# A change to a kernel

A Trainium2 kernel in raw Bass. Each change is traced through the code before it is run; then its result is given, and at the end why.

## The inputs

From the reference program:

~~~python
D_MODEL = 2048
BATCH = 1
SEQ = 512
DEPTH = 1
CTX_LEN = 256
GRID_W = 64
EPS = 1e-6
MIX_W = D_MODEL
HY_W = D_MODEL // 4
MLA_HEADS = 8
MLA_DN = 128
MLA_DR = 64
MLA_DV = 128
MLA_W = MLA_HEADS * MLA_DV
Q_RANK = D_MODEL // 4
KV_RANK = D_MODEL // 8
POOL_W = D_MODEL // 4
POOL_WINDOWS = (2, 4, 8, 16)
N_POOL_GROUPS = len(POOL_WINDOWS)
POOL_GROUP = POOL_W // N_POOL_GROUPS
SHORT_CONV = 3
FILTER_EMB = 33
FILTER_BANDS = (FILTER_EMB - 1) // 2
FILTER_HIDDEN = 64
DECAY_TARGET = 1e-2
FAST_DECAY = 0.3
SLOW_DECAY = 1.5
ROPE_BASE = 10000.0
Q_BLOCK = 128
ATTN_SCALE = (MLA_DN + MLA_DR) ** -0.5
OFF_HY = 0
OFF_HY_G = OFF_HY + 3 * HY_W
OFF_Q = OFF_HY_G + HY_W
OFF_KV = OFF_Q + Q_RANK
OFF_KR = OFF_KV + KV_RANK
OFF_MLA_G = OFF_KR + MLA_DR
OFF_POOL = OFF_MLA_G + MLA_W
OFF_POOL_G = OFF_POOL + POOL_W
N_IN = OFF_POOL_G + POOL_W
kernel_name = "hybrid_hyena_mla_pool_prefix_dit"
~~~

The reference program's inputs, by name, type and shape:

~~~text
x: float32 [1, 512, 2048]
c: float32 [1, 2048]
ctx: float32 [1, 256, 2048]
c_ctx: float32 [2048]
norm_g: float32 [1, 2048]
w_ada: float32 [1, 2048, 6144]
b_ada: float32 [1, 6144]
w_in: float32 [1, 2048, 4928]
hy_conv_w: float32 [1, 3, 1536]
hy_conv_b: float32 [1, 1536]
hf_w1: float32 [1, 33, 64]
hf_b1: float32 [1, 64]
hf_freq: float32 [1, 64]
hf_w2: float32 [1, 64, 64]
hf_b2: float32 [1, 64]
hf_w3: float32 [1, 64, 2048]
hy_bias: float32 [1, 2, 512]
q_norm_g: float32 [1, 512]
w_uq: float32 [1, 512, 1536]
kv_norm_g: float32 [1, 256]
w_ukv: float32 [1, 256, 2048]
w_pool: float32 [1, 4, 128, 128]
pool_scale: float32 [1, 512]
w_out: float32 [1, 2048, 2048]
final_norm_g: float32 [2048]
~~~

## The kernel

This version passes the check below. Parts that the changes do not touch are left out, as marked.

~~~python
import math
from contextlib import ExitStack
import numpy as np
import concourse.bass as bass
from concourse import mybir
F32 = mybir.dt.float32
F32R = mybir.dt.float32r
ALU = mybir.AluOpType
ACT = mybir.ActivationFunctionType
AX = mybir.AxisListType
P = 128
D = 2048
KT = D // P
L = 512
LC = 256
LK = L + LC
EPS = 1e-6
HEADS, DN, DR, DV = 8, 128, 64, 128
# ... lines 19 to 21 left out
P_CW, P_CB, P_HB, P_QG, P_KG, P_PS = 48, 84, 96, 104, 108, 110
N_PAR = 114
T_POOL, T_Q = 13, 17
U_KV = 21 * L
U_COLS = U_KV + 3 * LK
A_TILES = 5
# ... lines 28 to 35 left out
EARLY, LATE = 2, 12
# ... lines 37 to 43 left out
def backbone(nc, mem, t, out):
    U, UG, at = mem["U"], mem["UG"], mem["at"]
    ident, ones, eps = mem["ident"], mem["ones"], mem["eps"]
    with ExitStack() as ctx:
        def alloc(name, cols, dt=F32):
            return ctx.enter_context(nc.sbuf_tensor(name, [P, cols], dt))
        def sem(name):
            return ctx.enter_context(nc.semaphore(name))
        first_in, silu_c = alloc("first_in", 2 * KT + 131 + N_PAR + 2), alloc("silu_c", 2 * KT)
        cond, hf = first_in[:, 0:2 * KT], first_in[:, 2 * KT:2 * KT + 131]
        par, comb = first_in[:, 2 * KT + 131:2 * KT + 131 + N_PAR], first_in[:, 2 * KT + 131 + N_PAR:]
        mod, scale_bias = alloc("mod", 4 * KT), alloc("scale_bias", KT)
        nrm, small, shift_cols = alloc("nrm", 8), alloc("hy_small", 8), alloc("shift_cols", 8)
        psum = ctx.enter_context(nc.psum_tensor("pp", [P, 8, 512], F32))
        ps = [psum[:, i, :] for i in range(8)]
        AW = A_TILES * P
        FREE = 43.75
# ... lines 61 to 63 left out
        TAB, TMP = FREE + 42, FREE + 54
# ... lines 65 to 67 left out
        shift_x, shift_c = at("shift_x", TMP + 0.5, AW), at("shift_c", TMP + 1.75, 3 * P)
# ... lines 69 to 73 left out
        wa_hi, wa_lo = at("wa_hi", 36.5, 2 * AW, F32R), at("wa_lo", 39, 2 * AW, F32R)
# ... lines 75 to 78 left out
        T = at("temps", TMP, 5 * L)
        K = at("spectrum", 8, 8 * L)
# ... lines 81 to 95 left out
        v_hi, v_lo = at("v_hi", FREE + 27, 6 * 256, F32R), at("v_lo", FREE + 30, 6 * 256, F32R)
        pt_hi, pt_lo = at("pt_hi", FREE + 33, 6 * L, F32R), at("pt_lo", TAB + 10, 6 * L, F32R)
# ... lines 98 to 104 stand in the diff
        wo_places = (FREE, FREE + 5, FREE + 10)
        wo_raw = [at(f"wo_raw{i}", p, 2048) for i, p in enumerate(wo_places)]
        wo_low_ = [at(f"wo_lo{i}", p, 2048, F32R) for i, p in enumerate(wo_places)]
        wo_high_ = [at("wo_hi0", 19, 2048, F32R), at("wo_hi1", FREE + 16, 2048, F32R)]
        gate_rows_, gain, y_out = at("gate_rows", 25, D), at("gain", TAB + 10, D), at("y", FREE + 21, 4 * D)
        out_tmp, ss, rs = at("out_tmp", TAB + 14, L), at("row_sums", TAB + 15, 16), at("row_scale", TAB + 15.25, 12)
# ... lines 111 to 114 left out
        def wa_raw(j):
            return (wa_first if j < EARLY else wa_raw_)[:, (j % 2) * AW:(j % 2 + 1) * AW]
        def lane(x, s, n=1024, pitch=1024):
            return x[:, s * pitch:s * pitch + n]
# ... lines 119 to 163 left out
        def prob(s):
            return U[:, s * LK:(s + 1) * LK] if s < 2 else r_kv
        rope_c, rope_s = U[:, 3 * L:4 * L], U[:, 4 * L:5 * L]
        k_swapped, q_swapped = U[:, 9 * L:10 * L], at("q_swapped", FREE + 39, L)
        ta, tb = U[:, 5 * L:6 * L], U[:, 6 * L:7 * L]
# ... lines 169 to 174 stand in the diff
            return U[:, U_KV + i * LK:U_KV + (i + 1) * LK]
        k_rope = U[:, U_KV + 2 * LK:U_KV + 3 * LK]
# ... lines 177 to 184 left out
        def q_square(i):
            return (U[:, 0:L], U[:, L:2 * L], U[:, 2 * L:3 * L], ta)[i]
# ... lines 187 to 189 left out
        wa_in = [sem(f"wa_in{s}") for s in range(2)]
# ... lines 191 to 201 left out
        wa_hi_done, wa_lo_done = sem("wa_hi_done"), sem("wa_lo_done")
# ... lines 203 to 221 left out
        rope_in, wq_in, wk_in, wv_in = sem("rope_in"), sem("query_w_in"), sem("key_w_in"), sem("value_w_in")
        nsq_done, nsum_done, sum_mm = sem("norm_sq_done"), sem("norm_sum_done"), sem("norm_sum_mm")
        swap_in, gate_cut = sem("swap_in"), sem("gate_cut")
        kr_done, kr_cut = sem("kr_done"), sem("kr_cut")
        nrm_done, nrm_hi, nrm_lo = sem("nrm_done_a"), sem("nrm_hi"), sem("nrm_lo")
        wh_hi, wh_lo = sem("wh_hi_done"), sem("wh_lo_done")
# ... lines 228 to 234 stand in the diff
        pool_done, pool_mm, pool_out = sem("pool_done"), sem("pool_mm"), sem("pool_out")
        rope_step, st_max, st_rec = sem("dve_step_a"), sem("st_max"), sem("st_rec")
        xr_in = sem("x_rows_and_gain_in")
        wo_in = [sem(f"wo_in{s}") for s in range(3)]
        mix_hi, mix_lo, gate_out = sem("mix_hi"), sem("mix_lo"), sem("gate_out")
# ... lines 240 to 246 stand in the diff
            else:
# ... lines 248 to 255 left out
        def chunk_done(eng, n):
            if n % 4 == 3:
                eng.wait_ge(tile_mm, 2 * (n // 4) + 2)
            else:
                eng.wait_ge(mmc_done, 3 * (n // 4) + n % 4 + 1)
        block = ctx.enter_context(nc.Block())
        @block.sync
        def _(eng):
# ... lines 264 to 273 left out
            def load_ada(b):
                if b >= 3:
                    eng.wait_ge(ada_mm, b - 2)
                dst, src = (ada[b % 3][:, 0:2048], t["w_scale"][b]) if b < EARLY else (ada[b % 3][:], t["w_ada"][b - EARLY])
                eng.dma_start(dst, src).then_inc(ada_in[b % 3], 16)
            def load_wa(j):
                if j >= 2:
# ... lines 281 to 287 stand in the diff
            eng.dma_start(UG[:, 0:L], t["xT"][:, 0:L]).then_inc(first_x_in, 16)
# ... lines 289 to 301 left out
            def swap_rows(dst, src):
                eng.dma_start(dst[0::2, :], src[1::2, :]).then_inc(swap_in, 16)
# ... lines 304 to 310 stand in the diff
                    chunk_done(eng, n - KW)
                eng.dma_start(lane(wb_raw, n % KW), t["wb"][n, :, :]).then_inc(wb_in[n % KW], 16)
# ... lines 313 to 326 left out
            for n in range(KW, 4 * B_GROUPS):
# ... lines 328 to 344 left out
                if slot == TC[0] + 9:
                    eng.wait_ge(g_sum, 8)
                    load_decay(5)
# ... lines 348 to 354 stand in the diff
                    if k >= 2:
# ... lines 356 to 358 left out
                    eng.dma_start(gate_raw[:, (k % 2) * 2048:(k % 2 + 1) * 2048], t["w_gate"][k, :, :]).then_inc(gate_in[k % 2], 16)
# ... lines 360 to 365 stand in the diff
            def load(p, part, signal):
                eng.dma_start(head_raw[:, part[0]:part[1]], t["w_heads"][p, :, part[0]:part[1]]).then_inc(signal, 16)
            chunk_done(eng, 64)
            load(0, WQ, wq_in)
# ... lines 370 to 375 stand in the diff
                eng.wait_ge(wh_lo, 3 * p - 1)
# ... lines 377 to 379 left out
                eng.wait_ge(wh_lo, 3 * p - 0)
# ... lines 381 to 399 left out
            for i in range(4):
                eng.wait_ge(fin_done, 2 * i + (1 if i == 3 else 2))
                a, b = 1024, 1536 if i == 3 else D
                eng.dma_start(out[i * P:(i + 1) * P, a:b], y_out[:, i * D + a:i * D + b]).then_inc(stored, 16)
                if i < 3:
# ... lines 405 to 411 stand in the diff
        @block.gpsimd
        def _(eng):
            steps = [0]
            def link(ins):
                steps[0] += 1
                ins.then_inc(pool_step, 1)
                eng.wait_ge(pool_step, steps[0])
            for j in range(KT):
                s = j % 2
# ... lines 421 to 427 stand in the diff
                    a, b = squares[:, 0:L], squares[:, L:2 * L]
                    if l == 0:
                        if o:
                            eng.wait_ge(norm_mm, 1)
                        eng.tensor_tensor(total, a, b, ALU.add).then_inc(sq_sum, 1)
                    else:
# ... lines 434 to 440 stand in the diff
                x = U[:, (T_POOL + g) * L:(T_POOL + g + 1) * L]
# ... lines 442 to 451 left out
                link(eng.tensor_tensor(s[:, 0:8], s[:, 0:8], edge[:, 16 * g:16 * g + 8], ALU.mult))
                link(eng.tensor_tensor(s[:, L - 8:L], s[:, L - 8:L], edge[:, 16 * g + 8:16 * g + 16], ALU.mult))
# ... lines 454 to 459 stand in the diff
                    n = 4 * b + tok
# ... lines 461 to 470 stand in the diff
            eng.dma_start(mem["ident"][:], t["ident"]).then_inc(ident_in, 16)
# ... lines 472 to 521 left out
            def rows_of_w(j):
# ... lines 523 to 529 stand in the diff
            eng.wait_ge(const, 3)
            eng.activation(spread[:].rearrange("p (k r) -> p k r", r=32)[:, :, 0:2],
                           silu_c[:].rearrange("p (k r) -> p k r", r=2), ACT.Copy).then_inc(silu_done, 1)
# ... lines 533 to 688 left out
            def query_squares():
                eng.wait_ge(nrm_done, 2)
                eng.wait_ge(kr_done, 1)
                for i in range(4):
                    eng.wait_ge(ev_done, 23 + i)
                    eng.activation(q_square(i), q_t(i), ACT.Square).then_inc(nsq_done, 1)
            def query_root():
                eng.wait_ge(sum_mm, 5)
# ... lines 697 to 702 stand in the diff
            def query_high():
                for i in range(4):
                    eng.wait_ge(nrm_done, i + 3)
                    eng.activation(qn_hi[:, i * L:(i + 1) * L], q_t(i), ACT.Copy).then_inc(nrm_hi, 1)
# ... lines 707 to 729 left out
            def value_tiles(p, b):
                eng.wait_ge(v_mm, 3 * p + b + 1)
                eng.activation(v_hi[:, b * L:(b + 1) * L], ps[6 if b == 1 else 7][:], ACT.Copy).then_inc(v_hi_done, 1)
# ... lines 733 to 758 left out
            def mixed(k):
# ... lines 760 to 762 left out
                if k == 4:
# ... lines 764 to 769 stand in the diff
            def wo_high(n):
                eng.wait_ge(wo_in[n % 3], 16 * (n // 3) + 16)
                if n >= 2:
# ... lines 773 to 778 stand in the diff
# ... lines 779 to 792 left out
            for n in range(4 * B_GROUPS):
# ... lines 794 to 826 left out
                if n == TC[1] + 6:
# ... lines 828 to 845 stand in the diff
# ... lines 846 to 880 left out
            for n in range(34):
# ... lines 882 to 887 left out
                if not ahead:
# ... lines 889 to 895 stand in the diff
# ... lines 896 to 933 left out
            for tok in range(4):
                row_squares(3, tok)
                eng.wait_ge(osq_done, 13 + tok)
                eng.wait_ge(row_sum, 1 + tok)
                eng.activation(rs[:, 3 * tok + 1:3 * tok + 2], ss[:, 4 * tok + 3:4 * tok + 4], ACT.Sqrt, bias=rs[:, 3 * tok:3 * tok + 1],
# ... lines 939 to 945 stand in the diff
            eng.dma_start(out[3 * P:4 * P, 0:L], y_out[:, 3 * D:3 * D + L]).then_inc(stored, 16)
            eng.wait_ge(fin_done, 8)
            eng.dma_start(out[3 * P:4 * P, 1536:D], y_out[:, 3 * D + 1536:4 * D]).then_inc(stored, 16)
        @block.vector
        def _(eng):
            steps = [0]
            def link(ins):
                steps[0] += 1
                ins.then_inc(step, 1)
                eng.wait_ge(step, steps[0])
# ... lines 956 to 967 left out
            def first_context(j):
# ... lines 969 to 971 left out
                eng.scalar_tensor_tensor(out=lane(c_lo, s, LC, LC), in0=c_tile(j), scalar=m[:, 3:4], in1=lane(c_hi, s, LC, LC),
                                         op0=ALU.mult, op1=ALU.subtract).then_inc(a_lo_done, 1)
            def shifted(j):
# ... lines 975 to 986 stand in the diff
# ... lines 987 to 1216 left out
            def context_sum():
                eng.wait_ge(nsq_done, 2)
# ... lines 1219 to 1238 stand in the diff
                link(eng.tensor_tensor(q_square(2), q_square(2), q_square(3), ALU.add))
                eng.tensor_tensor(q_square(0), q_square(0), q_square(2), ALU.add).then_inc(nsum_done, 1)
            def query_norm():
                for i in range(4):
# ... lines 1243 to 1254 stand in the diff
            def query_low():
                for i in range(4):
                    eng.wait_ge(nrm_hi, i + 3)
                    eng.tensor_tensor(qn_lo[:, i * L:(i + 1) * L], q_t(i), qn_hi[:, i * L:(i + 1) * L], ALU.subtract).then_inc(nrm_lo, 1)
# ... lines 1259 to 1282 left out
            def value_tiles(p, b):
                eng.wait_ge(v_hi_done, 3 * p + b + 1)
                eng.tensor_tensor(v_lo[:, b * L:(b + 1) * L], ps[6 if b == 1 else 7][:], v_hi[:, b * L:(b + 1) * L],
                                  ALU.subtract).then_inc(v_lo_done, 1)
            def rope_cos(p):
                eng.wait_ge(qr_copy, p + 1)
                if p:
# ... lines 1290 to 1301 stand in the diff
                eng.wait_ge(qr_hi, h + 1)
                r, o = (slice(64, P), slice(0, 64)) if h % 2 else (slice(0, 64), slice(64, P))
                q = qr[:, (h % 2) * L:(h % 2 + 1) * L]
                eng.tensor_tensor(q[o, :], tb[r, :], q[r, :], ALU.subtract).then_inc(qr_lo, 1)
# ... lines 1306 to 1317 left out
            def low(n):
                eng.wait_ge(pt_hi_done, n + 1)
                o = (n % 4) * P
                lo, hi = (z[:].rearrange("p (k q) -> p k q", k=6)[:, :, o:o + P] for z in (pt_lo, pt_hi))
                eng.tensor_tensor(lo, psum[:, 4:6, :].rearrange("p a b -> p (a b)")[:, 0:LK].rearrange("p (k q) -> p k q", k=6),
                                  hi, ALU.subtract).then_inc(pt_lo_done, 1)
# ... lines 1324 to 1327 left out
            def pooled(g):
                eng.wait_ge(pool_mm, g + 1)
                x = UG[:, (12 + g) * L:(13 + g) * L]
                eng.scalar_tensor_tensor(out=x, in0=ps[7][:], scalar=par[:, P_PS + g:P_PS + g + 1], in1=x,
                                         op0=ALU.mult, op1=ALU.mult).then_inc(pool_out, 1)
# ... lines 1333 to 1338 stand in the diff
            def residual(b, tok):
                n = 4 * b + tok
# ... lines 1341 to 1348 stand in the diff
            normed(1)
# ... lines 1350 to 1353 left out
            for n in range(4 * B_GROUPS):
# ... lines 1355 to 1436 left out
                if n == 65:
# ... lines 1438 to 1463 stand in the diff
                    key_weights(0)
# ... lines 1465 to 1472 left out
            for n in range(34):
# ... lines 1474 to 1482 stand in the diff
                if i == 6:
# ... lines 1484 to 1502 stand in the diff
                    value_tiles(p, 1)
                    value_tiles(p, 2)
# ... lines 1505 to 1528 left out
            wo_low(3)
            eng.wait_ge(gate_out, 1)
# ... lines 1531 to 1536 stand in the diff
            for tok in range(4):
                r = rs[:, 3 * tok:3 * tok + 1]
# ... lines 1539 to 1552 left out
        def _(eng):
            def at_work(n):
                for _ in range(n):
                    eng.matmul(ps[5][:, 0:P], ones[:], ones[:], start=True, stop=True)
            def ada_vectors(b):
                if b:
                    eng.wait_ge(mod_scale, b - (b > LATE))
                if b > EARLY:
                    eng.wait_ge(mod_done, b - EARLY + (EARLY - 1) * (b > LATE))
                eng.wait_ge(ada_in[b % 3], 16 * (b // 3) + 16)
# ... lines 1563 to 1569 stand in the diff
                                    ada[b % 3][:, kk * n:(kk + 1) * n], start=kk < 4, stop=kk >= KT - 4,
# ... lines 1571 to 1577 left out
            def tile(i, j):
                first, last, s = j == 0, j == KT - 1, j % 2
# ... lines 1580 to 1595 stand in the diff
                eng.matmul(ps[7][:, 256:512], ones[:], rstd[:, r * LC:(r + 1) * LC], start=True, stop=True).then_inc(sum_mm, 1)
# ... lines 1597 to 1613 left out
            at_work(4)
# ... lines 1615 to 1620 stand in the diff
                if j:
                    eng.wait_ge(wa_lo_done, j + 1)
# ... lines 1623 to 1685 left out
            def passes(dst, ws, xs, first, last):
                for m, (w, x) in enumerate(((ws[0], xs[0]), (ws[0], xs[1]), (ws[1], xs[0]))):
                    mm = eng.matmul(dst, w, x, start=first and m == 0, stop=last and m == 2)
                return mm
# ... lines 1690 to 1798 left out
            for n in range(4 * B_GROUPS):
                half_chunk(n, 0)
                for o in range(2):
# ... lines 1802 to 1816 left out
                    if n - TC[o] in UNTURNED:
# ... lines 1818 to 1830 stand in the diff
                        inverse(2 * o + 1)
            def both(hi, lo, a, n, rows=slice(None)):
                return hi[rows, a:a + n], lo[rows, a:a + n]
# ... lines 1834 to 1859 left out
            def value_tiles(p, b):
                eng.wait_ge(wh_lo, 3 * p + 3)
                if b == 0:
                    eng.wait_ge(k_lo_done, 4 * p + 4)
                elif b == 1 and p:
                    eng.wait_ge(o_done, 2 * p)
                elif b == 2:
                    eng.wait_ge(v_lo_done, 3 * p + 1)
                for i in range(2):
                    for k in range(2):
                        mm = passes(ps[6 if b == 1 else 7][:, i * 256:(i + 1) * 256], both(kv_hi, kv_lo, k * LK + (2 * b + i) * P, P),
                                    both(wh_hi_, wh_lo_, WV[0] + k * 256, 256), k == 0, k == 1)
                mm.then_inc(v_mm, 1)
            def rope_queries(p):
                eng.wait_ge(wh_lo, 3 * p + 1)
                if p:
                    eng.wait_ge(v_lo_done, 3 * p - 1)
# ... lines 1877 to 1886 stand in the diff
# ... lines 1887 to 1911 left out
            def values(h):
# ... lines 1913 to 1919 left out
                elif h < 6:
                    eng.wait_ge(qr_copy, p + 2)
                for k in range(6):
# ... lines 1923 to 1935 stand in the diff
                hi, lo = wo_high_[n % 2], wo_low_[n % 3]
# ... lines 1937 to 1952 left out
# ... lines 1953 to 1959 stand in the diff
# ... lines 1960 to 1966 left out
                if n in (32, 33):
                    eng.wait_ge(e_done, n - 1)
# ... lines 1969 to 1974 stand in the diff
                    pooled(n - 29)
# ... lines 1976 to 1980 left out
                if i == 0:
# ... lines 1982 to 1988 stand in the diff
                    value_tiles(p, 2)
# ... lines 1990 to 2026 left out
        def at(name, tile, cols, dt=F32):
            return nc.alloc_sbuf_tensor_at(name, [P, cols], dt, offset=base + int(tile * 2048))
        mem["at"], mem["UG"], mem["U"] = at, alloc("UG", KT * L), alloc("U", U_COLS)
        backbone(nc, mem, t, out)
def layout(inputs):
# ... lines 2032 to 2035 left out
    par = np.concatenate([
        cols(b_ada[:D], 16), cols(b_ada[D:2 * D], 16), cols(f["norm_g"][0], 16),
        cols(f["hy_conv_w"][0], 36), cols(f["hy_conv_b"][0], 12), cols(f["hy_bias"][0], 8),
        cols(f["q_norm_g"][0], 4), cols(f["kv_norm_g"][0], 2), cols(f["pool_scale"][0], 4)], axis=1)
    o_hg, o_q, o_kv, o_kr, o_mg, o_pool, o_pg = 1536, 2048, 2560, 2816, 2880, 3904, 4416
# ... lines 2041 to 2052 stand in the diff
    blocks = np.concatenate([ss[:, :, EARLY:LATE], late, ss[:, :, LATE:]], axis=2)
    gate = w_ada[:, 2 * D:]
# ... lines 2055 to 2075 left out
    inv = (f32(10000.0) ** (-np.arange(16, dtype=f32) / f32(16))).astype(f32)
# ... lines 2077 to 2085 stand in the diff
        at = np.concatenate([np.arange(8), np.arange(L - 8, L)])
        edge[g] = 2 * h / (np.minimum(at + h, L) - np.maximum(at - h, 0))
# ... lines 2088 to 2090 left out
    ukv = np.concatenate([ukv[..., 0, :DN], ukv[..., 1, :DN], ukv[..., 0, DN:], ukv[..., 1, DN:]], axis=-1)
    uk, uv = ukv[..., :2 * DN], ukv[..., 2 * DN:]
# ... lines 2093 to 2099 stand in the diff
        "x": np.ascontiguousarray(f["x"][0]), "gain": f["final_norm_g"].reshape(1, D), "b_gate": b_ada[2 * D:].reshape(1, D),
# ... lines 2101 to 2127 left out
~~~

## The check

Each version is built for the chip and then run in the instruction-level simulator with its race detector on. The run must end, and the outputs must be finite and agree with the reference within bounds. A version can fail by a data race, a semaphore race, a deadlock, NaN or inf, wrong values, a read of memory that it has not written, or a refusal by the build. The simulator fills memory that was never written with NaN and refuses most reads of bytes that still belong to an earlier tile.

## Change 1, to the kernel above

~~~diff
--- before.py
+++ after.py
@@ -98,7 +98,7 @@
         qn_hi, qn_lo = at("qn_hi", TAB, 4 * L, F32R), at("qn_lo", 16 + T_Q, 4 * L, F32R)
         kv_hi, kv_lo = at("kv_hi", TAB + 4, 2 * LK, F32R), at("kv_lo", 37, 2 * LK, F32R)
         kr_hi, kr_lo = at("kr_hi", TAB + 7, LK, F32R), (at("kr_lo0", 40, LK, F32R), at("kr_lo1", TAB + 8.5, LK, F32R))
-        wp, swap, edge, st = at("w_pool", TMP + 4, 4 * P), at("swap", 24.5, P), at("edge", 24.75, 64), at("softmax_stats", 24.875, 16)
+        wp, edge, st = at("w_pool", TMP + 4, 4 * P), at("edge", 24.75, 64), at("softmax_stats", 24.875, 16)
         m_lo = at("m_lo", 0, KT * L, F32R)
         m_hi = [at(f"m_hi{k}", p, L, F32R) for k, p in enumerate(
             [TAB + i for i in range(7)] + [FREE + 39, FREE + 40, FREE + 41, FREE + 20, FREE + 9] + [16 + T_Q + i for i in range(4)])]
@@ -169,6 +169,10 @@
         r_kv = U[:, 7 * L:7 * L + LK]
         pads = [U[:, 9 * L + i * 528:9 * L + (i + 1) * 528] for i in range(3)]
         WQ, WK, WV = (0, 1536), (1536, 2048), (2048, 2560)
+        sum_hi, sum_lo = at("sum_hi", 41.5, LK, F32R), at("sum_lo", 16, LK, F32R)
+        pool_hi = [at(f"pool_hi{g}", p, L, F32R) for g, p in enumerate((41.5, 42.5, FREE + 40, FREE + 41))]
+        pool_lo = [at(f"pool_lo{g}", 16 + T_POOL + g, L, F32R) for g in range(4)]
+        wp_hi, wp_lo = at("w_pool_hi", FREE + 4, 4 * P, F32R), at("w_pool_lo", TMP + 4, 4 * P, F32R)
         def q_t(i):
             return U[:, (T_Q + i) * L:(T_Q + i + 1) * L]
         def kv_t(i):
@@ -228,7 +232,7 @@
         q_mm, q_hi_done, q_lo_done = sem("q_mm"), sem("q_hi_done"), sem("q_lo_done")
         k_mm, k_hi_done, k_lo_done = sem("key_mm"), sem("k_hi_done"), sem("k_lo_done")
         v_mm, v_hi_done, v_lo_done = sem("v_mm"), sem("v_hi_done"), sem("v_lo_done")
-        r_mm, qr_copy, qr_mm, qr_sin, qr_rot = (sem(n) for n in ("r_mm", "qr_copy", "qr_mm", "qr_sin", "qr_rot"))
+        r_mm, qr_copy, qr_sin, qr_rot = (sem(n) for n in ("r_mm", "qr_copy", "qr_sin", "qr_rot"))
         qr_hi, qr_lo = sem("qr_hi"), sem("qr_lo")
         s_mm, max_done, e_done, p_done = sem("s_mm"), sem("max_done"), sem("e_done"), sem("p_done")
         t_mm, pt_hi_done, pt_lo_done, pv_mm, o_done = sem("t_mm"), sem("pt_hi_done"), sem("pt_lo_done"), sem("pv_mm"), sem("o_done")
@@ -240,7 +244,7 @@
         wo_hi, wo_lo, wo_mm, mm_done = sem("wo_hi_done"), sem("wo_lo_done"), sem("wo_mm"), sem("wo_bank_mm")
         oscaled, res_done, osq_done, fin_done, stored = (sem("out_scaled"), sem("y_done_o"), sem("sq_done_o"),
                                                                      sem("fin_done"), sem("stored"))
-        row_sum, row_scale, gained, fin_act = sem("row_sum"), sem("row_scale_done"), sem("gained"), sem("fin_act")
+        wo_gated, row_sum, row_scale, gained, fin_act = sem("wo_gated"), sem("row_sum"), sem("row_scale_done"), sem("gained"), sem("fin_act")
         def out_chunk_done(eng, n):
             if n % 4 == 3:
                 eng.wait_ge(mm_done, n + 1)
@@ -281,7 +285,7 @@
                     eng.wait_ge(wa_lo_done, j - 1)
                 if j >= EARLY + 2:
                     eng.wait_ge(row_sums, shifts_of(j - 2))
-                eng.dma_start(wa_raw(j), t["wa"][j, :, :]).then_inc(wa_in[j % 2], 16)
+                eng.dma_start(wa_raw(j)[:, 0:AW - DR], t["wa"][j, :, :]).then_inc(wa_in[j % 2], 16)
             eng.dma_start(ada[0][:, 0:1024], t["w_scale"][0, :, 0:1024]).then_inc(ada_in[0], 16)
             eng.dma_start(ada[0][:, 1024:2048], t["w_scale"][0, :, 1024:2048]).then_inc(hf_in, 16)
             load_wa(0)
@@ -304,7 +308,8 @@
                 eng.dma_start(dst[1::2, :], src[0::2, :]).then_inc(swap_in, 16)
             def swap_queries(p):
                 eng.wait_ge(qr_copy, p + 1)
-                eng.wait_ge(qr_sin, p)
+                if p:
+                    eng.wait_ge(qr_sin, p)
                 swap_rows(q_swapped[:], ta)
             def load_b(n):
                 if n >= KW:
@@ -348,7 +353,7 @@
                     load_decay(6)
                 if slot == 40:
                     eng.wait_ge(y_done, 12)
-                    for dst, name in ((rope_c, "rope_c"), (rope_s, "rope_s"), (swap[:], "swap"), (wp[:], "w_pool"), (edge[:], "edge")):
+                    for dst, name in ((rope_c, "rope_c"), (rope_s, "rope_s"), (wp[:], "w_pool"), (edge[:], "edge")):
                         eng.dma_start(dst, t[name]).then_inc(rope_in, 16)
                 k = slot - GATES + 2
                 if 0 <= k < KT:
@@ -360,6 +365,11 @@
                 if slot == 46:
                     eng.wait_ge(evA_done, 8)
                     swap_rows(k_swapped, k_rope[:, 0:L])
+                if slot == 54:
+                    eng.wait_ge(kr_done, 1)
+                    eng.wait_ge(nrm_done, 2)
+                    eng.dma_start(r_kv[0:64, :], k_rope[64:128, :]).then_inc(swap_in, 16)
+                    eng.dma_start(r_kv[64:128, :], k_rope[0:64, :]).then_inc(swap_in, 16)
                 if slot == 63:
                     eng.wait_ge(pool_done, 4)
                     eng.dma_start(gate_rows_[:], t["b_gate"].to_broadcast([P, D])).then_inc(gate_in[0], 16)
@@ -370,6 +380,7 @@
             load(0, WK, wk_in)
             chunk_done(eng, 65)
             load(0, WV, wv_in)
+            swap_queries(0)
             for p in range(1, 4):
                 eng.wait_ge(wh_lo, 3 * p - 2)
                 load(p, WQ, wq_in)
@@ -405,7 +416,7 @@
                     eng.wait_ge(fin_act, 2 * i + 2)
                     a, b = 0, 1024
                 else:
-                    eng.wait_ge(gained, 13)
+                    eng.wait_ge(fin_act, 8)
                     a, b = L, 2 * L
                 eng.dma_start(out[i * P:(i + 1) * P, a:b], y_out[:, i * D + a:i * D + b]).then_inc(stored, 16)
             eng.wait_ge(stored, 160)
@@ -421,7 +432,9 @@
                 eng.wait_ge(wa_hi_done, j + 1)
                 if j >= 2:
                     eng.wait_ge(mmA_done, j - 1)
-                eng.tensor_tensor(lane(wa_lo, s, AW, AW), wa_raw(j), lane(wa_hi, s, AW, AW), ALU.subtract).then_inc(wa_lo_done, 1)
+                raw, hi = wa_raw(j), lane(wa_hi, s, AW, AW)
+                eng.tensor_tensor(lane(wa_lo, s, 4 * P, AW), raw[:, 0:4 * P], hi[:, 0:4 * P], ALU.subtract)
+                eng.tensor_tensor(hi[:, AW - DR:AW], raw[:, 4 * P:AW - DR], hi[:, 4 * P:AW - DR], ALU.subtract).then_inc(wa_lo_done, 1)
             for o in range(2):
                 for l in range(4):
                     eng.wait_ge(taps_sq, 4 * o + l + 1)
@@ -434,7 +447,15 @@
                         link(eng.tensor_tensor(a, a, b, ALU.add))
                         eng.tensor_tensor(total, total, a, ALU.add).then_inc(sq_sum, 1)
                         eng.wait_ge(sq_sum, 4 * o + l + 1)
-            eng.wait_ge(rope_in, 80)
+            for i, x in enumerate((prob(0), q_square(0))):
+                hi = sum_hi[:, 0:L if i else LK]
+                eng.wait_ge(nsum_done, 3 * i + 1)
+                if i:
+                    eng.wait_ge(sum_mm, 4)
+                eng.tensor_copy(hi, x).then_inc(nsum_done, 1)
+                eng.wait_ge(nsum_done, 3 * i + 2)
+                eng.tensor_tensor(sum_lo[:, 0:L if i else LK], x, hi, ALU.subtract).then_inc(nsum_done, 1)
+            eng.wait_ge(rope_in, 64)
             for g in range(4):
                 eng.wait_ge(ev_done, 27 + g)
                 half = 1 << g
@@ -454,6 +475,15 @@
                 link(eng.tensor_scalar(s, s, 1.0 / (2 * half), 1.0, ALU.mult, ALU.mult))
                 eng.tensor_tensor(x, s, x, ALU.subtract).then_inc(pool_done, 1)
                 eng.wait_ge(pool_done, g + 1)
+            chunk_done(eng, 65)
+            eng.wait_ge(sum_mm, 5)
+            for g in range(4):
+                x = U[:, (T_POOL + g) * L:(T_POOL + g + 1) * L]
+                link(eng.tensor_copy(pool_hi[g][:], x))
+                eng.tensor_tensor(pool_lo[g][:], x, pool_hi[g][:], ALU.subtract).then_inc(pool_done, 1)
+            eng.wait_ge(wh_lo, 12)
+            link(eng.tensor_copy(wp_hi[:], wp[:]))
+            eng.tensor_tensor(wp_lo[:], wp[:], wp_hi[:], ALU.subtract).then_inc(pool_done, 1)
             eng.wait_ge(xr_in, 80)
             for b in range(3):
                 for tok in range(4):
@@ -461,10 +491,6 @@
                     eng.wait_ge(osq_done, n + 1)
                     yy = y_out[:, tok * D + b * L:tok * D + (b + 1) * L]
                     eng.tensor_tensor(yy, yy, gain[:, b * L:(b + 1) * L], ALU.mult).then_inc(gained, 1)
-            eng.wait_ge(gained, 12)
-            eng.wait_ge(row_scale, 4)
-            yy = y_out[:, 3 * D + L:3 * D + 2 * L]
-            eng.tensor_scalar(yy, yy, rs[:, 11:12], None, ALU.mult).then_inc(gained, 1)
         @block.scalar
         def _(eng):
             eng.dma_start(feats, t["feats"]).then_inc(feat_in, 16)
@@ -523,7 +549,7 @@
                 eng.wait_ge(wa_in[j % 2], 16 * (j // 2) + 16)
                 if j >= 2:
                     eng.wait_ge(mmA_done, j - 1)
-                eng.activation(lane(wa_hi, j % 2, AW, AW), wa_raw(j), ACT.Copy).then_inc(wa_hi_done, 1)
+                eng.activation(lane(wa_hi, j % 2, AW - DR, AW), wa_raw(j)[:, 0:AW - DR], ACT.Copy).then_inc(wa_hi_done, 1)
             eng.wait_ge(cond_in, 16)
             eng.activation(silu_c[:], cond, ACT.Silu).then_inc(silu_done, 1)
             eng.wait_ge(silu_done, 1)
@@ -697,6 +723,7 @@
                 eng.activation(tb, ps[4][:], ACT.Sqrt, bias=eps[:, 0:1], scale=1.0 / 512).then_inc(root_done, 1)
             def context_high():
                 eng.wait_ge(comb_mm, KT + 2)
+                eng.wait_ge(kr_done, 2)
                 eng.activation(kr_hi[:], k_rope, ACT.Copy).then_inc(kr_cut, 1)
                 for i in range(2):
                     eng.activation(kv_hi[:, i * LK:(i + 1) * LK], kv_t(i), ACT.Copy).then_inc(nrm_hi, 1)
@@ -764,6 +791,8 @@
                     eng.wait_ge(v_mm, 12)
                 if 4 <= k < 12:
                     eng.wait_ge(o_done, k - 3)
+                if k in (8, 9):
+                    eng.wait_ge(pool_mm, k - 5)
                 if k >= 12:
                     eng.wait_ge(pool_out, k - 11)
                 eng.activation(m_hi[k][:], UG[:, k * L:(k + 1) * L], ACT.Copy).then_inc(mix_hi, 1)
@@ -773,6 +802,8 @@
                     out_chunk_done(eng, n - 2)
                 elif n == 0:
                     eng.wait_ge(qr_lo, 8)
+                if n >= 12:
+                    eng.wait_ge(wo_gated, n - 11)
                 eng.activation(wo_high_[n % 2][:], wo_raw[n % 3][:], ACT.Copy).then_inc(wo_hi, 1)
             def row_squares(b, tok):
                 n = 4 * b + tok
@@ -828,18 +859,18 @@
                     last_centre()
                 if n == 41:
                     context_squares()
-                if n == 44:
+                if n == 45:
                     context_root()
                 if n == 53:
                     query_squares()
                 if n == GATES + KT:
                     eng.wait_ge(row_sums, 2 * KT)
                     eng.activation(gate_hi[:], gate_acc[:], ACT.Copy).then_inc(gate_cut, 1)
-                if n == 57:
+                if n == 58:
                     query_root()
-                if n == 58:
+                if n == 59:
                     context_high()
-                if n == 60:
+                if n == 62:
                     query_high()
                 if n == 66:
                     query_weights(0)
@@ -889,7 +920,7 @@
                     high(n - 2)
                 if 27 <= n < 31:
                     mixed(n - 27)
-                if n == 28:
+                if n == 29:
                     wo_high(0)
                 if p == 4:
                     continue
@@ -939,7 +970,7 @@
                                scale=1.0 / D).then_inc(root_done, 1)
                 eng.wait_ge(row_scale, tok + 1)
                 eng.wait_ge(gained, 9 + tok)
-                for q in range(1 if tok == 3 else 2):
+                for q in range(2):
                     yy = y_out[:, tok * D + q * L:tok * D + (q + 1) * L]
                     eng.activation(yy, yy, ACT.Copy, scale=rs[:, 3 * tok + 2:3 * tok + 3]).then_inc(fin_act, 1)
             eng.wait_ge(fin_act, 7)
@@ -975,12 +1006,16 @@
                 w = wa_raw(j)
                 eng.wait_ge(wa_in[j % 2], 16 * (j // 2) + 16)
                 eng.wait_ge(mod_done, shifts_of(j))
-                for dst, x, sh in ((shift_x, w, mod[:, 4 * j:4 * j + 1]), (shift_c, w[:, 2 * P:], mod[:, 4 * j + 1:4 * j + 2])):
+                if j == EARLY:
+                    eng.memset(shift_x[:, AW - DR:AW], 0.0)
+                    eng.memset(shift_c[:, 3 * P - DR:3 * P], 0.0)
+                for dst, x, sh in ((shift_x[:, 0:AW - DR], w[:, 0:AW - DR], mod[:, 4 * j:4 * j + 1]),
+                                   (shift_c[:, 0:3 * P - DR], w[:, 2 * P:AW - DR], mod[:, 4 * j + 1:4 * j + 2])):
                     if j == EARLY:
-                        ins = eng.tensor_scalar(dst[:], x, sh, None, ALU.mult)
+                        ins = eng.tensor_scalar(dst, x, sh, None, ALU.mult)
                     else:
                         eng.wait_ge(row_sums, shifts_of(j) - 1)
-                        ins = eng.scalar_tensor_tensor(out=dst[:], in0=x, scalar=sh, in1=dst[:], op0=ALU.mult, op1=ALU.add)
+                        ins = eng.scalar_tensor_tensor(out=dst, in0=x, scalar=sh, in1=dst, op0=ALU.mult, op1=ALU.add)
                 ins.then_inc(row_sums, 1)
             def square_sum(k):
                 s = k % 2
@@ -1219,20 +1254,24 @@
                 eng.tensor_tensor(prob(0), prob(0), prob(1), ALU.add).then_inc(nsum_done, 1)
             def context_reciprocal(part):
                 eng.wait_ge(root_done, 5)
-                a, b = (0, L) if part == 0 else (L, LK)
+                a, b = part * 256, part * 256 + 256
                 link(eng.reciprocal(r_kv[:, a:b], prob(1)[:, a:b]))
-            def context_norm():
-                for i in range(2):
-                    x = kv_t(i)
-                    eng.scalar_tensor_tensor(out=x, in0=x, scalar=par[:, P_KG + i:P_KG + i + 1], in1=r_kv,
-                                             op0=ALU.mult, op1=ALU.mult).then_inc(nrm_done, 1)
-            def key_rotation():
-                eng.wait_ge(rope_in, 80)
+            def context_norm(i):
+                x = kv_t(i)
+                eng.scalar_tensor_tensor(out=x, in0=x, scalar=par[:, P_KG + i:P_KG + i + 1], in1=r_kv,
+                                         op0=ALU.mult, op1=ALU.mult).then_inc(nrm_done, 1)
+            def key_cosine():
+                eng.wait_ge(rope_in, 64)
                 eng.wait_ge(evA_done, 8)
                 link(eng.tensor_tensor(ta, k_rope[:, 0:L], rope_c, ALU.mult))
+            def key_rotation():
                 eng.wait_ge(swap_in, 32)
                 link(eng.tensor_tensor(k_rope[:, 0:L], k_swapped, rope_s, ALU.mult))
                 eng.tensor_tensor(k_rope[:, 0:L], k_rope[:, 0:L], ta, ALU.add).then_inc(kr_done, 1)
+            def key_halves():
+                eng.wait_ge(kr_done, 1)
+                eng.wait_ge(swap_in, 64)
+                eng.tensor_tensor(k_rope, k_rope, r_kv, ALU.add).then_inc(kr_done, 1)
             def query_sum():
                 eng.wait_ge(nsq_done, 6)
                 link(eng.tensor_tensor(q_square(0), q_square(0), q_square(1), ALU.add))
@@ -1243,12 +1282,13 @@
                     x = q_t(i)
                     eng.scalar_tensor_tensor(out=x, in0=x, scalar=par[:, P_QG + i:P_QG + i + 1], in1=tb,
                                              op0=ALU.mult, op1=ALU.mult).then_inc(nrm_done, 1)
-            def context_low():
+            def rotary_low():
                 eng.wait_ge(kr_cut, 1)
                 eng.memset(kr_lo[1][0:64, :].bitcast(F32), 0.0).then_inc(kr_cut, 1)
                 link(eng.tensor_tensor(kr_lo[1][64:128, :], k_rope[64:128, :], kr_hi[64:128, :], ALU.subtract))
                 eng.memset(kr_lo[0][64:128, :].bitcast(F32), 0.0).then_inc(kr_cut, 1)
                 eng.tensor_tensor(kr_lo[0][0:64, :], k_rope[0:64, :], kr_hi[0:64, :], ALU.subtract).then_inc(kr_cut, 1)
+            def context_low():
                 for i in range(2):
                     eng.wait_ge(nrm_hi, i + 1)
                     eng.tensor_tensor(kv_lo[:, i * LK:(i + 1) * LK], kv_t(i), kv_hi[:, i * LK:(i + 1) * LK], ALU.subtract).then_inc(nrm_lo, 1)
@@ -1290,12 +1330,9 @@
                     eng.wait_ge(qr_hi, 2 * p)
                 eng.tensor_tensor(tb, ta, rope_c, ALU.mult).then_inc(rope_step, 1)
             def rope_sin(p):
-                if p == 0:
-                    eng.wait_ge(qr_mm, 1)
-                else:
-                    eng.wait_ge(swap_in, 32 * p + 32)
+                eng.wait_ge(swap_in, 32 * p + 96)
                 eng.wait_ge(rope_step, p + 1)
-                eng.tensor_tensor(ta, ps[2][:] if p == 0 else q_swapped[:], rope_s, ALU.mult).then_inc(qr_sin, 1)
+                eng.tensor_tensor(ta, q_swapped[:], rope_s, ALU.mult).then_inc(qr_sin, 1)
                 eng.wait_ge(qr_sin, p + 1)
                 eng.tensor_tensor(tb, tb, ta, ALU.add).then_inc(qr_rot, 1)
             def rope_low(h):
@@ -1333,6 +1370,12 @@
             def mixed(k):
                 eng.wait_ge(mix_hi, k + 1)
                 eng.tensor_tensor(m_lo[:, k * L:(k + 1) * L], UG[:, k * L:(k + 1) * L], m_hi[k][:], ALU.subtract).then_inc(mix_lo, 1)
+            def gate_into(n):
+                eng.wait_ge(wo_in[n % 3], 16 * (n // 3) + 16)
+                w = wo_raw[n % 3].rearrange("p (k c) -> p k c", k=4)
+                g = gate_rows_[:, 3 * L:4 * L]
+                g = bass.AP(tensor=g.tensor, offset=g.offset, ap=[list(g.ap[0]), [0, 4], list(g.ap[1])])
+                eng.tensor_tensor(w, w, g, ALU.mult).then_inc(wo_gated, 1)
             def wo_low(n):
                 eng.wait_ge(wo_hi, n + 1)
                 eng.tensor_tensor(wo_low_[n % 3][:], wo_raw[n % 3][:], wo_high_[n % 2][:], ALU.subtract).then_inc(wo_lo, 1)
@@ -1341,8 +1384,9 @@
                 eng.wait_ge(mm_done, n + 1)
                 yy = y_out[:, tok * D + b * L:tok * D + (b + 1) * L]
                 bank = psum[:, 4 * (b % 2) + tok, :]
-                eng.tensor_tensor(bank, bank, gate_rows_[:, b * L:(b + 1) * L], ALU.mult).then_inc(oscaled, 1)
-                eng.wait_ge(oscaled, n + 1)
+                if b < 3:
+                    eng.tensor_tensor(bank, bank, gate_rows_[:, b * L:(b + 1) * L], ALU.mult).then_inc(oscaled, 1)
+                    eng.wait_ge(oscaled, n + 1)
                 eng.tensor_tensor(yy, bank, yy, ALU.add).then_inc(res_done, 1)
             chunk_low(0)
             normed(0)
@@ -1438,26 +1482,33 @@
                     gate_rows_done()
                 if n == 42:
                     context_sum()
-                if n in (46, 47):
+                if n in (46, 47, 48):
                     context_reciprocal(n - 46)
-                if n == 48:
-                    context_norm()
-                if n == 49:
+                if n in (49, 50):
+                    context_norm(n - 49)
+                if n == 51:
+                    key_cosine()
+                if n == 52:
                     key_rotation()
                 if n == 55:
                     query_sum()
                 if n == GATES + KT + 1:
                     eng.wait_ge(gate_cut, 1)
                     eng.tensor_tensor(gate_lo[:], gate_acc[:], gate_hi[:], ALU.subtract).then_inc(gate_cut, 1)
-                if n == 58:
+                if n == 57:
+                    key_halves()
+                if n in (59, 60):
                     eng.wait_ge(root_done, 6)
-                    link(eng.reciprocal(tb, tb))
-                if n == 59:
+                    half = tb[:, (n - 59) * 256:(n - 58) * 256]
+                    link(eng.reciprocal(half, half))
+                if n == 61:
                     query_norm()
-                if n == 60:
+                if n == 62:
+                    rotary_low()
+                if n == 63:
+                    query_low()
+                if n == 64:
                     context_low()
-                if n == 62:
-                    query_low()
                 if n == 66:
                     query_weights(0)
                 if n == 67:
@@ -1474,9 +1525,15 @@
                 p, i = n // 8, n % 8
                 if n < 32:
                     peak(n)
+                if n == 29:
+                    low(n - 2)
                 if 1 <= n <= 32:
                     norm(n - 1)
-                if n >= 2:
+                if n == 30:
+                    wo_low(0)
+                if n in (30, 31, 32):
+                    pooled(n - 29)
+                if n >= 2 and n != 29:
                     low(n - 2)
                 if i == 2 and p:
                     gate(2 * p - 1)
@@ -1484,19 +1541,17 @@
                     if p < 3:
                         keys(2 * p + 2, 1)
                     gate(2 * p)
-                if n in (29, 30, 31, 32):
-                    pooled(n - 29)
+                if n == 29:
+                    pooled(0)
                 if 27 <= n < 31:
                     mixed(n - 27)
-                if n == 29:
-                    wo_low(0)
                 if p == 4:
                     continue
                 if i == 0:
-                    rope_low(2 * p + 1)
                     keys(2 * p + 1, 0)
                 if i == 1:
                     keys(2 * p + 1, 1)
+                    rope_low(2 * p + 1)
                 if i == 2:
                     value_tiles(p, 0)
                 if i == 3:
@@ -1531,6 +1586,8 @@
             eng.wait_ge(xr_in, 80)
             for n in range(4, 16):
                 wo_low(n)
+                if 11 <= n < 15:
+                    gate_into(n + 1)
                 if n % 4 == 1 and n > 4:
                     for tok in range(4):
                         residual(n // 4 - 1, tok)
@@ -1563,7 +1620,7 @@
                 n = P if b < EARLY else 256
                 for kk in range(KT):
                     if b == 0 and kk == 8:
-                        at_work(2)
+                        at_work(1)
                         eng.wait_ge(hf_in, 16)
                     strip = kk % 4
                     mm = eng.matmul(ps[7][32 * strip:32 * strip + 32, 256 - n:256], spread[:, 32 * kk:32 * kk + 32],
@@ -1580,16 +1637,21 @@
                 hh, hl = a_hi[:, s * L:(s + 1) * L], a_lo[:, s * L:(s + 1) * L]
                 ch, cl = lane(c_hi, s, LC, LC), lane(c_lo, s, LC, LC)
                 a, b = (lane(w, s, AW, AW)[:, i * P:(i + 1) * P] for w in (wa_hi, wa_lo))
-                for n, (w, x) in enumerate(((a, hh), (b, hh), (a, hl)) if first else ((a, hh), (a, hl), (b, hh))):
+                if i == 4:
+                    xs, cs = ((a, hh), (a, hl)), ((a, ch), (a, cl))
+                else:
+                    xs = ((a, hh), (b, hh), (a, hl)) if first else ((a, hh), (a, hl), (b, hh))
+                    cs = ((a, ch), (a, cl), (b, ch))
+                for n, (w, x) in enumerate(xs):
                     if first and i == 0 and n:
                         eng.wait_ge(*((a_lo_done, 1) if n == 2 else (wa_lo_done, 1)))
-                    mm = eng.matmul(ps[i][:], w, x, start=first and n == 0, stop=last and n == 2)
+                    mm = eng.matmul(ps[i][:], w, x, start=first and n == 0, stop=last and n == len(xs) - 1)
                 if i >= 2:
                     if j == 0 and i == 2:
                         eng.wait_ge(a_lo_done, 2)
                     o = ps[5 + (i - 2) // 2][:, (i % 2) * LC:(i % 2 + 1) * LC]
-                    for n, (w, x) in enumerate(((a, ch), (a, cl), (b, ch))):
-                        mm = eng.matmul(o, w, x, start=first and n == 0 and i != 3, stop=last and n == 2, skip_group_check=True)
+                    for n, (w, x) in enumerate(cs):
+                        mm = eng.matmul(o, w, x, start=first and n == 0 and i != 3, stop=last and n == len(cs) - 1, skip_group_check=True)
                 return mm
             def square_sums(r):
                 eng.wait_ge(sum_done, KT)
@@ -1615,6 +1677,7 @@
             hidden(0)
             eng.wait_ge(silu_done, 2)
             ada_vectors(0)
+            at_work(2)
             combine(0)
             at_work(4)
             for j in range(KT):
@@ -1818,13 +1881,17 @@
                         unturned(2 * o + UNTURNED.index(n - TC[o]))
                 if n == GATES + KT + 2:
                     gate_sums()
-                if n == 43:
-                    eng.wait_ge(nsum_done, 1)
-                    eng.matmul(ps[4][:], ones[:], prob(0)[:, 0:L], start=True, stop=True)
-                    eng.matmul(ps[5][:, 0:LC], ones[:], prob(0)[:, L:LK], start=True, stop=True).then_inc(sum_mm, 1)
-                if n == 56:
-                    eng.wait_ge(nsum_done, 2)
-                    eng.matmul(ps[4][:], ones[:], q_square(0), start=True, stop=True).then_inc(sum_mm, 1)
+                if n == 44:
+                    eng.wait_ge(nsum_done, 3)
+                    for x in (sum_hi, sum_lo):
+                        eng.matmul(ps[4][:], ones[:].bitcast(F32R), x[:, 0:L], start=x is sum_hi, stop=x is not sum_hi)
+                        mm = eng.matmul(ps[5][:, 0:LC], ones[:].bitcast(F32R), x[:, L:LK], start=x is sum_hi, stop=x is not sum_hi)
+                    mm.then_inc(sum_mm, 1)
+                if n == 57:
+                    eng.wait_ge(nsum_done, 6)
+                    for x in (sum_hi, sum_lo):
+                        mm = eng.matmul(ps[4][:], ones[:].bitcast(F32R), x[:, 0:L], start=x is sum_hi, stop=x is not sum_hi)
+                    mm.then_inc(sum_mm, 1)
                 half_chunk(n, 1)
                 for o in range(2):
                     if n - TC[o] == INVERSE[1]:
@@ -1877,10 +1944,6 @@
                 for k in range(4):
                     mm = passes(ps[6][:], both(wh_hi_, wh_lo_, k * 384 + 2 * P, P), both(qn_hi, qn_lo, k * L, L), k == 0, k == 3)
                 mm.then_inc(r_mm, 1)
-            def first_rope_swap():
-                eng.wait_ge(qr_copy, 1)
-                eng.wait_ge(rope_in, 80)
-                eng.matmul(ps[2][:], swap[:], ta, start=True, stop=True).then_inc(qr_mm, 1)
             def scores(n):
                 h, qt, s = n // 4, n % 4, n % 2
                 hh = h % 2
@@ -1923,13 +1986,12 @@
                     mm = passes(ps[6][:], both(v_hi, v_lo, k * 256 + hh * P, P), both(pt_hi, pt_lo, k * L, L), k == 0, k == 5)
                 mm.then_inc(pv_mm, 1)
             def pooled(g):
-                eng.wait_ge(pool_done, g + 1)
+                eng.wait_ge(pool_done, 9)
                 if g:
                     eng.wait_ge(pool_out, g)
                 else:
                     eng.wait_ge(v_lo_done, 12)
-                eng.matmul(ps[7][:], wp[:, g * P:(g + 1) * P], U[:, (T_POOL + g) * L:(T_POOL + g + 1) * L],
-                           start=True, stop=True).then_inc(pool_mm, 1)
+                passes(ps[7][:], both(wp_hi, wp_lo, g * P, P), both(pool_hi[g], pool_lo[g], 0, L), True, True).then_inc(pool_mm, 1)
             def out_part(b, c, tok):
                 n = 4 * b + c
                 eng.wait_ge(wo_lo, n + 1)
@@ -1953,7 +2015,6 @@
             rope_queries(0)
             queries(0)
             keys(0, 0)
-            first_rope_swap()
             keys(0, 1)
             queries(1)
             for n in range(34):
@@ -1969,6 +2030,8 @@
                     out_part(0, 0, n - 31)
                 if n == 29:
                     pooled(0)
+                if n == 2:
+                    value_tiles(0, 0)
                 if n >= 2:
                     turn(n - 2)
                 if n in (30, 31, 32):
@@ -1982,7 +2045,7 @@
                     keys(2 * p + 1, 0)
                 if i == 1:
                     keys(2 * p + 1, 1)
-                if i == 2:
+                if i == 2 and p:
                     value_tiles(p, 0)
                 if i == 3:
                     value_tiles(p, 1)
@@ -2041,12 +2104,12 @@
     def tile(o):
         return w_in[:, o:o + P]
     k_rope = w_in[:, o_kr:o_kr + DR]
-    first = [tile(0), tile(P), tile(o_kv), tile(o_kv + P), np.concatenate([k_rope, k_rope], axis=1)]
+    first = [tile(0), tile(P), tile(o_kv), tile(o_kv + P), k_rope]
     rest = ([tile(i * P) for i in range(2, 8)] + [tile(o_mg + i * P) for i in range(4)]
             + [tile(i * P) for i in range(8, 12)] + [tile(o_hg + i * P) for i in range(4)]
             + [tile(o_mg + i * P) for i in range(4, 8)] + [tile(o_q + i * P) for i in range(4)]
             + [tile(o_pool + i * P) for i in range(4)] + [tile(o_pg + i * P) for i in range(4)])
-    wa = np.concatenate(first, axis=1).reshape(KT, P, A_TILES * P)
+    wa = np.concatenate(first, axis=1).reshape(KT, P, A_TILES * P - DR)
     wb = np.concatenate(rest, axis=1).reshape(CH, CH, P, B_GROUPS, 256).transpose(3, 0, 2, 1, 4)
     ss = np.stack([w_ada[:, :D].reshape(KT, P, KT, P), w_ada[:, D:2 * D].reshape(KT, P, KT, P)], axis=3)
     late = np.stack([w_ada[:, :P].reshape(KT, P, P), w_ada[:, P:2 * P].reshape(KT, P, P)], axis=2)[:, :, None]
@@ -2077,9 +2140,6 @@
     pos = np.arange(L)
     ang = np.concatenate([(pos // 64).astype(f32)[:, None] * inv, (pos % 64).astype(f32)[:, None] * inv], axis=1)
     ang = np.tile(np.repeat(ang.T, 2, axis=0), (2, 1))
-    swap = np.zeros((P, P), f32)
-    swap[np.arange(1, P, 2), np.arange(0, P, 2)] = 1.0
-    swap[np.arange(0, P, 2), np.arange(1, P, 2)] = 1.0
     edge = np.ones((4, 16), f32)
     for g in range(4):
         h = 1 << g
@@ -2093,7 +2153,7 @@
     w_heads = np.concatenate([uq.transpose(2, 1, 0, 3).reshape(4, P, 1536), uk.transpose(2, 1, 0, 3).reshape(4, P, 512),
                               uv.transpose(2, 1, 0, 3).reshape(4, P, 512)], axis=2)
     return {
-        "rope_c": np.cos(ang).astype(f32), "rope_s": (np.sin(ang) * np.tile([[-1.0], [1.0]], (64, 1))).astype(f32), "swap": swap,
+        "rope_c": np.cos(ang).astype(f32), "rope_s": (np.sin(ang) * np.tile([[-1.0], [1.0]], (64, 1))).astype(f32),
         "edge": np.tile(edge.reshape(1, 64), (P, 1)),
         "w_pool": np.ascontiguousarray(f["w_pool"][0].transpose(1, 0, 2)).reshape(P, 4 * P),
         "w_heads": np.ascontiguousarray(w_heads),
~~~

### Trace

**Step 1. Hunks in order.**
- Allocation: `swap` tile goes; `sum_hi` (41.5), `sum_lo` (16), `pool_hi`, `pool_lo`, `wp_hi` (FREE+4) and `wp_lo` (TMP+4) arrive.
- Semaphores: `qr_mm` out, `wo_gated` in.
- `wa` shrinks from 640 to 576 columns; sync, scalar, gpsimd, vector and PE `tile` follow.
- Sync: `swap_queries(0)`, four rope DMAs, slot 54 half-swap of `k_rope` into `r_kv`, last store on `fin_act` 8.
- Gpsimd: split `wa_lo`, norm-sum splits, pool splits; the last y scaling goes.
- Scalar: slots 45, 58, 59, 62 and 29 move; new waits; two scalings for tok 3.
- Vector: shift memsets, reciprocals in thirds, `key_cosine`, `key_halves`, `gate_into`, reordering.
- PE: two-pass tile 4, F32R sums at 44 and 57, no `first_rope_swap`, `value_tiles(0, 0)` earlier.
- Layout: `k_rope` once, no `swap`.

**Step 2. Does tile 4 still form k_rope?** AW=640, so raw holds columns 0:576. Scalar writes hi 0:576. Gpsimd writes `wa_lo` 0:512, and `hi[:, AW - DR:AW]` (576:640) = raw 512:576 − hi 512:576. Tile 4's stationary operand is hi 512:640: 64 high columns, then their 64 low ones. `((a, hh), (a, hl))` gives the high product in rows 0:64 and the low one in 64:128; stop falls on n=1. The third pass is dropped legitimately.

**Step 3. Are those bytes ready and free?** Scalar and gpsimd write disjoint columns, and both have `mmA_done, j - 1` for j≥2. The PE waits `wa_lo_done, j + 1` for j≥1, and inside tile 0 for j=0. The first gpsimd subtract carries no increment. The Trainium skill says each Q7 core starts N+1 after its share of N and an instruction completes when all eight are done, so the second's increment covers the first.

**Step 4. Shift sums.** Column ranges are 0:576 of 640, and 256:576 into 0:320 of 384. The remaining 64 of each are memset at `j == EARLY`, before the first `row_sums`. Rows 64:128 get no shift, so adding the halves counts it once.

**Step 5. Adding the halves.** Rotation is linear, with tables tiled over both halves. Vector 52 gives `kr_done` 1 and 49–50 give `nrm_done` 2. Slot 54 waits for both, so `r_kv` has no reader left, then swaps the 64-row halves. `swap_in` goes 32 → 64; `key_halves` waits 64 and gives `kr_done` 2; scalar 59 waits 2 before `kr_hi`. `rotary_low` at 62 waits `kr_cut` 1. The chain has no cycle.

**Step 6. Query swap counts.** `rope_sin(p)` waits `32 * p + 96`: p=0 is 96 and p=1 is 128, matching two 16s per swap after 64. Can the query swap meet the wait for 64? `qr_copy` 1 follows `r_mm`, which follows the normalised queries; vector made those after `key_halves`. Ordered. The `if p` around `qr_sin` removes only a wait for 0.

**Step 7. Norm sums.** U appears to start at tile 16 (`qn_lo` at 16+T_Q, `kv_lo` at 37), so `sum_lo` is in place over `prob(0)`. `nsum_done`: vector 1, gpsimd 2 and 3, PE 44 waits 3; vector 4, gpsimd 5 and 6, PE 57 waits 6. Could vector's 4 come before gpsimd's 3? `query_sum` needs `nsq_done` 6, whose squares wait `nrm_done` 2, which stems from the root after `sum_mm` 4, after nsum 3. No. Gpsimd also waits `sum_mm, 4` before reusing `sum_hi`. The PE increments `sum_mm` once per sum, to 4 and 5. The groups interleaved at 44 lie in different banks. `ones` bitcast to F32R is exact, and the kernel already feeds F32-written zeros as F32R in `kr_lo`. The earlier tenant of 41.5 to 43.75 is not printed.

**Step 8. Moved slots.** Root at scalar 45; thirds at vector 46–48 cover 768 columns. Query root at scalar 58 follows PE 57; halves at 59–60, norm 61, high and low 62–63. `query_low` now increments `nrm_lo` before `context_low`. The PE wait on it is left out. `rope_queries` shows none; for a wait before it, a total of 6 would be order-free, a wait for 2 would not. This remains open.

**Step 9. Pool splits.** `pool_done` reaches 4 from the windows, 8 from the splits, 9 from `wp`. Sync waits 4 and PE 9. `pool_hi[0:2]` covers 41.5 to 43.5 after `sum_mm` 5. `pool_hi[2]` and `[3]` are FREE+40 and +41, clear of `q_swapped` and `pt_hi`; `chunk_done(eng, 65)` guards tenants whose lines are omitted. `m_hi[8]` and `[9]` reuse them after `pool_mm` 3 and 4. `wp_hi` occupies FREE+4..5, between `wo_raw0` and `wo_raw1`, after `wh_lo` 12. `pool_lo` and `wp_lo` are in place, after a `link` on the copy.

**Step 10. Attention tail by hand.** Vector 29: peak(29), low(27), norm(28), pooled(0). low(27) needs PE turn(27), which follows PE `pooled(0)`; that needs `v_lo_done` 12 from n≤28 and gpsimd's 9. norm(27) was done at 28. Vector 30: norm(29), wo_low(0), pooled(1), low(28). PE 30: turn(28) needs low(27) and norm(28), both done; pooled(1) needs `pool_out` 1, done at 29. Vector 32: pooled(3) precedes low(30); PE turn(30) needs low(29), done at 31. `wo_low(0)` has scalar 29's `wo_high(0)`. No circle appears.

**Step 11. `value_tiles(0, 0)` and `rope_low`.** At PE 2 it needs `k_lo_done` 4, supplied by vector `keys(1, 1)` at 1. `rope_low(1)` at 1 is before head 1's scores at 4.

**Step 12. `gate_into`.** Called after wo_low(11..14) for n=12..15. At 11 it waits `wo_in[0]` 80: the load needs chunk 9, which has `wo_lo` 10, and residual(0) ran at n=5. At 14, chunk 12 needs banks 4–7, freed by residual(1) at 9. Scalar waits `wo_gated, n - 11`: 1 to 4. The view is [128, 4, 512] with a zero-step gate, a legal vector input. Residual 3 then skips the gate; only vector waits on `oscaled`, under `b < 3`. `wo_raw[n % 3].rearrange` works on a handle, an ordinary form.

**Step 13. Ends.** `fin_act` reaches 8; scalar waits 7, sync 8. `gained` stops at 12, as scalar needs. Four rope DMAs give 64, matching the printed waits.

**Step 14. Weighing.** No printed line yields a fault. The riskiest new access is gpsimd's write into `wa_hi` 576:640, closed by `mmA_done, j - 1` and `wa_lo_done, j + 1`. Doubt remains over unseen tenants of 41.5 and FREE+40, which would show as a data race, and over the hidden `nrm_lo` wait. The forecast is a pass.

Verdict before the run: it passes the check (chance of passing: 77 in 100).

### Result

The version failed with a data race.

~~~text
RaceCondition: Single-core race (core 0)
READ(silu_c) without proper synchronization with prior op WRITE(sum_hi_157) which is Pool instruction #52, but this READ is only synchronized with Pool instructions through #51.
Prior Instruction I-675 :  PL TensorCopy wait:S[norm_sum_done]>=1 out=[dt.float32r@sum_hi_157_set:[[768, 128], [1, 768]]] in=[dt.float32@U_set:[[13056, 128], [1, 768]]]  update:S[norm_sum_done]++1
Current Instruction I-3155 : DVE TensorScalarPtr wait:S[weight_row_sums]>=20 out=[dt.float32@gate_acc_100_set:[[2048, 128], [1, 2048]]] in=[dt.float32@w_gate_raw_99_set:[[4096, 128], [1, 2048]], dt.float32@silu_c_set+8:[[32, 128], [1, 1]], dt.float32@gate_acc_100_set:[[2048, 128], [1, 2048]]] op0=AluOpType.mult reverse0=False op1=AluOpType.add reverse1=False apply_transpose=False is_tensor_scalar_addr=False is_scalar_tensor_tensor=True is_tensor_tensor_scan=False negate_second_output=False  update:S[weight_row_sums]++1
~~~

## Trying a fix

The vector multiply-add into `gate_acc` reads `silu_c` while Pool's `tensor_copy` to `sum_hi`, released by `norm_sum_done` 1, has written its bytes. U has 21 tiles plus 3 × 1.5, from tile 16, and ends at 41.5, where `sum_hi` starts. The overlap shows small tensors there; `first_in` with `par` is likely the first. `pool_hi[0]` and `pool_hi[1]` make the same slip. A wait would leave the values overwritten, so the splits need dead bytes. `prob(1)`, tiles 17.5 to 19, is dead from `context_sum` until the root, and again after `query_sum`; it fits `sum_hi` exactly. The pool splits can share FREE+40 and FREE+41: groups 2 and 3 follow `pool_mm` 1 and 2, and `wp` becomes `pool_done` 7. This keeps every split.

~~~diff
--- before.py
+++ after.py
@@ -170,6 +170,6 @@
         pads = [U[:, 9 * L + i * 528:9 * L + (i + 1) * 528] for i in range(3)]
         WQ, WK, WV = (0, 1536), (1536, 2048), (2048, 2560)
-        sum_hi, sum_lo = at("sum_hi", 41.5, LK, F32R), at("sum_lo", 16, LK, F32R)
-        pool_hi = [at(f"pool_hi{g}", p, L, F32R) for g, p in enumerate((41.5, 42.5, FREE + 40, FREE + 41))]
+        sum_hi, sum_lo = at("sum_hi", 17.5, LK, F32R), at("sum_lo", 16, LK, F32R)
+        pool_hi = [at(f"pool_hi{g}", FREE + 40 + g, L, F32R) for g in range(2)]
         pool_lo = [at(f"pool_lo{g}", 16 + T_POOL + g, L, F32R) for g in range(4)]
         wp_hi, wp_lo = at("w_pool_hi", FREE + 4, 4 * P, F32R), at("w_pool_lo", TMP + 4, 4 * P, F32R)
@@ -480,9 +480,14 @@
             for g in range(4):
                 x = U[:, (T_POOL + g) * L:(T_POOL + g + 1) * L]
-                link(eng.tensor_copy(pool_hi[g][:], x))
-                eng.tensor_tensor(pool_lo[g][:], x, pool_hi[g][:], ALU.subtract).then_inc(pool_done, 1)
-            eng.wait_ge(wh_lo, 12)
-            link(eng.tensor_copy(wp_hi[:], wp[:]))
-            eng.tensor_tensor(wp_lo[:], wp[:], wp_hi[:], ALU.subtract).then_inc(pool_done, 1)
+                if g == 2:
+                    eng.wait_ge(wh_lo, 12)
+                    link(eng.tensor_copy(wp_hi[:], wp[:]))
+                    eng.tensor_tensor(wp_lo[:], wp[:], wp_hi[:], ALU.subtract).then_inc(pool_done, 1)
+                    eng.wait_ge(pool_done, 7)
+                if g >= 2:
+                    eng.wait_ge(pool_mm, g - 1)
+                link(eng.tensor_copy(pool_hi[g % 2][:], x))
+                eng.tensor_tensor(pool_lo[g][:], x, pool_hi[g % 2][:], ALU.subtract).then_inc(pool_done, 1)
+                eng.wait_ge(pool_done, g + 5 + (g >= 2))
             eng.wait_ge(xr_in, 80)
             for b in range(3):
@@ -1987,10 +1992,10 @@
                 mm.then_inc(pv_mm, 1)
             def pooled(g):
-                eng.wait_ge(pool_done, 9)
+                eng.wait_ge(pool_done, max(7, g + 6))
                 if g:
                     eng.wait_ge(pool_out, g)
                 else:
                     eng.wait_ge(v_lo_done, 12)
-                passes(ps[7][:], both(wp_hi, wp_lo, g * P, P), both(pool_hi[g], pool_lo[g], 0, L), True, True).then_inc(pool_mm, 1)
+                passes(ps[7][:], both(wp_hi, wp_lo, g * P, P), both(pool_hi[g % 2], pool_lo[g], 0, L), True, True).then_inc(pool_mm, 1)
             def out_part(b, c, tok):
                 n = 4 * b + c
~~~

Nothing new then lies between 41.5 and FREE. `sum_hi` reuses square bytes only after their sum, and its matmuls end before the root or later probabilities. `pool_done` runs 5, 6, 7, 8, 9, with PE waits 7, 7, 8, 9; gpsimd waits only for earlier matmuls, so there is no circle. `mixed(8)` and `mixed(9)` already wait for `pool_mm` 3 and 4. Unprinted users of FREE+40, FREE+41 and FREE+4, and the hidden `nrm_lo` waits, are the remaining risk. Chance of passing: 72 in 100.

The patched version passed the check.

The run confirms that the moves clear the race; the patched version was not run on a chip. The patch cures the fault. It gives up splitting groups 2 and 3 ahead of the first two pool products. "`pool_hi[0]` and `pool_hi[1]` make the same slip" is a guess for `pool_hi[1]`: the listed tensors likely end near 42.31, below 42.5. "gpsimd waits only for earlier matmuls" is false: it also waits for `wh_lo` 12.

## Why change 1 failed

Bytes that two tensors share need an order between the engines that use them, as the message shows; but while one tensor's values still have readers, order is not enough, and the other tensor has to lie elsewhere. Before the change the PE summed `prob(0)` directly, so no copy was needed at `U`'s end.

A chip would be harmed: gate scalars read after the copy hold normalisation squares. The Trainium skill's architecture overview calls unsynchronised concurrent access to the same memory a real hazard (not run).

The trace in hindsight. Step 7 went wrong. It ended "The earlier tenant of 41.5 to 43.75 is not printed" and left the place open, although the sizes and several likely tenants are printed, from `first_in, silu_c = alloc(...)` down to `shift_cols`. These come to 415 columns, likely ending near 42.31.

If `first_in` comes first, `par` occupies columns 163 to 276 of that run. `context_norm`, `query_norm` and `pooled` still read `par` after the copy, which would condemn the place even without the gate sums.

Step 9 likewise passes `pool_hi[0]` at 41.5: on that layout its 512 columns cover `silu_c` and the `P_PS` columns that `pooled` reads.

Step 14 did name unseen tenants of 41.5 as a possible data race, but its "No printed line yields a fault" is false, since the printed sizes put `sum_hi` at the end of `U`, and it forecast a pass. Its other doubts did not stop the patched version, which still uses FREE + 40 and keeps the `nrm_lo` order.

To carry over. When a change places a tensor at a hand-chosen address, add up the sizes allocated before it and list every tensor in its range with its last reader, including small constants read as per-partition scalars.
